# A change to a kernel

A Trainium2 kernel in raw Bass. Each change is traced through the code before it is run; then its result is given, and at the end why.

## The inputs

From the reference program:

~~~python
D_MODEL = 1024
BATCH = 1
SEQ = 128
DEPTH = 2
DEC_BATCH = 1
DEC_SEQ = 512
PAST_LEN = 128
GRID_W = 64
BLOCK = 128
WINDOW = 128
ATTN_HEADS = 8
KV_HEADS = 2
GROUP = ATTN_HEADS // KV_HEADS
HEAD_DIM = 64
D_ATTN = ATTN_HEADS * HEAD_DIM
D_ATTN_IN = D_ATTN + 2 * KV_HEADS * HEAD_DIM
RWKV_HEADS = 8
RWKV_HEAD_DIM = 64
D_RWKV = RWKV_HEADS * RWKV_HEAD_DIM
LORA_W = 64
LORA_A = 64
LORA_G = 128
D_RWKV_IN = 3 * D_RWKV + 2 * LORA_W + 2 * LORA_A + LORA_G
D_IN_AB = D_ATTN_IN + D_RWKV_IN
SHIFT_WIDTH = 3
ROPE_BASE = 10000.0
D_CONV = D_MODEL
CONV_WIDTH = 31
PEER_HEADS = 8
N_KEYS = 128
N_EXPERTS = N_KEYS * N_KEYS
D_QUERY = 256
PEER_TOPK = 16
N_EVEN = (DEPTH + 1) // 2
N_ODD = DEPTH // 2
RMS_EPS = 1e-6
LN_EPS = 1e-5
GN_EPS = 64e-5
kernel_name = 'hybrid_diffusion_prefix_trunk_step'
~~~

The reference program's inputs, by name, type and shape:

~~~text
x_prompt: float32 [1, 128, 1024]
x_sample: float32 [1, 512, 1024]
cache_k: float32 [1, 1, 128, 2, 64]
cache_v: float32 [1, 1, 128, 2, 64]
state_rwkv: float32 [1, 1, 2, 8, 64, 64]
c: float32 [1, 1024]
c_ctx: float32 [1024]
mod_w: float32 [2, 1024, 6144]
mod_b: float32 [2, 6144]
norm_g: float32 [2, 2, 1024]
ab_w_in: float32 [1, 1024, 2688]
ab_w_out: float32 [1, 1024, 1024]
ab_sink: float32 [1, 8]
ab_shift_w: float32 [1, 3, 1920]
ab_k_k: float32 [1, 512]
ab_k_a: float32 [1, 512]
ab_r_k: float32 [1, 512]
ab_w0: float32 [1, 2, 512]
ab_w2: float32 [1, 2, 64, 512]
ab_a0: float32 [1, 2, 512]
ab_a2: float32 [1, 2, 64, 512]
ab_g2: float32 [1, 128, 512]
ab_gn_g: float32 [1, 512]
ab_gn_b: float32 [1, 512]
cv_w_pw1: float32 [1, 1024, 2048]
cv_b_pw1: float32 [1, 2048]
cv_w_dw: float32 [1, 31, 1024]
cv_b_dw: float32 [1, 1024]
cv_ln_g: float32 [1, 1024]
cv_ln_b: float32 [1, 1024]
cv_w_pw2: float32 [1, 1024, 1024]
cv_b_pw2: float32 [1, 1024]
peer_w_q: float32 [2, 1024, 2048]
peer_keys: float32 [2, 2, 8, 128, 128]
peer_u: float32 [2, 16384, 1024]
peer_v: float32 [2, 16384, 1024]
final_g: float32 [1024]
~~~

## The kernel

This version passes the check below. Parts that the changes do not touch are left out, as marked.

~~~python
from contextlib import ExitStack
import numpy as np
import concourse.bass as bass
from concourse import mybir
F32 = mybir.dt.float32
U32 = mybir.dt.uint32
ALU = mybir.AluOpType
ACT = mybir.ActivationFunctionType
AXX = mybir.AxisListType.X
P = 128
D = 1024
KD = D // P
T_CTX, T_LAT = 128, 512
T = T_CTX + T_LAT
NT = T // P
DEPTH = 2
HEADS, KV, HD = 8, 2, 64
D_ATTN = HEADS * HD
D_AIN = D_ATTN + 2 * KV * HD
D_RW = 512
NCC = D_RW // P
# ... lines 22 to 24 left out
PH, NKEY, TOPK = 8, 128, 16
NEXP = NKEY * NKEY
GRID_W = 64
CH = 64
NEG = -1.0e30
LOW = -3.0e38
SQ = 384
# ... lines 32 to 100 left out
    def step(ins, wait=True):
# ... lines 102 to 107 left out
def phase_modulation(K):
    nc, io = K.nc, K.io
    NCH = 6 * D // 512
    RING = 4
    with ExitStack() as mem:
        sb = lambda n, s, d=F32: mem.enter_context(nc.sbuf_tensor(n, s, d))
# ... lines 114 to 117 left out
        rows = sb("mod_rows", [2, DEPTH, 6, D])
        normg = sb("mod_normg", [2, DEPTH, 2, D])
        ps = mem.enter_context(nc.psum_tensor("mod_ps", [P, 8, 512], F32))
# ... lines 121 to 125 left out
        with nc.Block() as block:
# ... lines 127 to 160 left out
            def _(dve):
# ... lines 162 to 164 left out
                for layer in range(DEPTH):
                    with dve.Fori(0, NCH // RING) as i:
                        for r in range(RING):
                            dve.wait_ge(chunk_done, i * RING + (layer * NCH + r + 1 + RING))
                            cols = bass.ds((i * RING + (layer * NCH + r)) * 512, 512)
# ... lines 170 to 177 left out
def phase_norm(K, layer, site, h, hT):
# ... lines 179 to 181 left out
    with ExitStack() as mem:
        sb = lambda n, s, d=F32: mem.enter_context(nc.sbuf_tensor(tag + n, s, d))
        rows = sb("rows", [P, 2, 2, D])
# ... lines 185 to 188 left out
        ps = mem.enter_context(nc.psum_tensor(tag + "ps", [P, 8, 512], F32))
        rows_in, squares, mean_done, root_done = K.sem(tag + "rows_in"), K.sem(tag + "squares"), K.sem(tag + "mean"), K.sem(tag + "root")
        rstd_done, scaled, h_done, turned, hT_done = (K.sem(tag + n) for n in ("rstd", "scaled", "h_done", "turned", "hT_done"))
        with nc.Block() as block:
# ... lines 193 to 222 left out
            def _(pe):
                for t in range(NT):
                    pe.wait_ge(h_done, t + 1)
                    for b in range(2):
# ... lines 227 to 229 left out
                        for k in range(4):
                            last = nc.tensor.transpose(ps[:, n % 8, k * P:(k + 1) * P], h[:, t, (4 * b + k) * P:(4 * b + k + 1) * P], ident[:])
                        last.then_inc(turned, 1)
def phase_experts(K, layer, h, hT, yacc):
# ... lines 234 to 236 left out
    R = 8
    G = TOPK
    PAIR = [0, 1, 2, 0, 1]
    QCHUNK = {0: 0, 2: 1}
    with ExitStack() as mem:
        sb = lambda n, s, d=F32: mem.enter_context(nc.sbuf_tensor(tag + n, s, d))
# ... lines 243 to 272 left out
        ps = mem.enter_context(nc.psum_tensor(tag + "ps", [P, 4, D], F32))
# ... lines 274 to 281 left out
        carried = K.sem(tag + "carried")
# ... lines 283 to 289 left out
        after = lambda hd, t: (hd + (t + 2) // NT, (t + 2) % NT)
        pair_of = lambda hd, a: 3 if not isinstance(hd, int) or hd > 1 else 3 - a
        with nc.Block() as block:
# ... lines 293 to 300 left out
            def _(pool):
# ... lines 302 to 326 left out
                def rows(hd):
# ... lines 328 to 345 left out
            def _(dve):
                def choosing(hd, t):
# ... lines 348 to 361 left out
                    V = nc.vector
# ... lines 363 to 431 left out
                def weigh(hd, t):
                    n = at(hd, t)
                    dve.wait_ge(gelu_ready, n + 1)
                    nc.vector.tensor_tensor(wgt[:, t, :], gelu[:, t, :], gate[:, bass.ds(n * G, G)], ALU.mult).then_inc(wgt_ready, 1)
# ... lines 436 to 451 left out
                dve.sem_inc(u_used, R)
# ... lines 453 to 470 left out
            def _(act):
# ... lines 472 to 484 left out
                def copy_queries(hd, a):
                    act.wait_ge(q_done, hd * 2 + (a + 3))
                    nc.scalar.copy(qT[:], ps[:, pair_of(hd, a), SQ:1024]).then_inc(q_copied, 1)
# ... lines 488 to 496 left out
                for b in range(4):
                    act.wait_ge(keys_turned, b + 1)
                    nc.scalar.copy(keysT[:, 4 * b:4 * b + 4, :].rearrange("p c n -> p (c n)"), ps[:, b, 0:512]).then_inc(keysT_done, 1)
# ... lines 500 to 511 left out
            def _(pe):
                def queries(hd, a):
# ... lines 514 to 519 left out
                    for k in range(KD):
                        nc.tensor.matmul(ps[:, b, SQ:512], wring[:, a, k, :], hT[:, k, 0:T_CTX], start=(k == 0), stop=(k == KD - 1))
                        last = nc.tensor.matmul(ps[:, b, 512:1024], wring[:, a, k, :], hT[:, k, T_CTX:T], start=(k == 0), stop=(k == KD - 1))
                    last.then_inc(q_done, 1)
                def score(hd, a):
                    pe.wait_ge(q_copied, hd * 2 + (a + 1))
                    for t in range(NT):
                        last = nc.tensor.matmul(ps[:, pair_of(hd, a), SQ + t * P:SQ + (t + 1) * P], qT[:, t * P:(t + 1) * P],
                                                keysT[:, bass.ds(hd * 2 + a, 1), :].rearrange("p a n -> p (a n)"), start=True, stop=True)
                    last.then_inc(s_done, 1)
# ... lines 530 to 542 left out
                pe.sem_inc(q_done, 2)
                pe.sem_inc(v_used, R)
                pe.wait_ge(keys_in, 16)
                for b in range(4):
                    for j in range(4):
                        c = 4 * b + j
                        last = nc.tensor.transpose(ps[:, b, j * P:(j + 1) * P], keys[:, (c % 2) * PH + c // 2, :], ident[:])
                    last.then_inc(keys_turned, 1)
# ... lines 551 to 560 left out
def phase_gate_add(K, layer, site, y, tag):
    nc = K.nc
    with ExitStack() as mem:
        rows = mem.enter_context(nc.sbuf_tensor(tag + "rows", [P, 2, D], F32))
        rows_in, gated, added = K.sem(tag + "rows_in"), K.sem(tag + "gated"), K.sem(tag + "added")
        with nc.Block() as block:
# ... lines 567 to 571 left out
            def _(dve):
                dve.wait_ge(rows_in, 32)
                nc.vector.tensor_tensor(y[:, 0, :], y[:, 0, :], rows[:, 0, :], ALU.mult).then_inc(gated, 1)
                nc.vector.tensor_tensor(y[:, 1:NT, :], y[:, 1:NT, :], rows[:, 1, :].unsqueeze(1).to_broadcast([P, NT - 1, D]), ALU.mult).then_inc(gated, 1)
# ... lines 576 to 581 left out
        sb = lambda n, s: mem.enter_context(nc.sbuf_tensor(f"peer{layer}_{n}", s, F32))
# ... lines 583 to 596 left out
def phase_vectors(K):
    nc, io = K.nc, K.io
    with ExitStack() as mem:
        rows = mem.enter_context(nc.sbuf_tensor("vec_rows", [P, 3, P], F32))
        ps = mem.enter_context(nc.psum_tensor("vec_ps", [P, 3, P], F32))
        rows_in, cleared, turned, copied = K.sem("vec_rows_in"), K.sem("vec_cleared"), K.sem("vec_turned"), K.sem("vec_copied")
        with nc.Block() as block:
            @block.sync
            def _(sp):
# ... lines 606 to 612 left out
                for j in range(2):
                    sp.dma_start(rows[0:TAP_ROWS, 1 + j, :], taps[j]).then_inc(rows_in, 16)
            @block.vector
            def _(dve):
                nc.vector.memset(rows[:], 0.0).then_inc(cleared, 1)
# ... lines 618 to 622 left out
            def _(pe):
                pe.wait_ge(rows_in, 16 * (len(VEC_ROWS) + 2))
                for j in range(3):
                    last = nc.tensor.transpose(ps[:, j, :], rows[:, j, :], K.ident[:])
                last.then_inc(turned, 1)
def phase_inproj(K, hT, qT, kT, vT, u):
# ... lines 629 to 633 left out
    with ExitStack() as mem:
        wring = mem.enter_context(nc.sbuf_tensor("in_wring", [P, RING, KD, P], F32))
        pad = mem.enter_context(nc.sbuf_tensor("in_pad", [P, RING, PAD], F32))
        ps = mem.enter_context(nc.psum_tensor("in_ps", [P, RING, 1024], F32))
# ... lines 638 to 641 left out
        with nc.Block() as block:
            @block.sync
            def _(sp):
# ... lines 645 to 652 left out
                with sp.Fori(0, (NB - NA) // RING) as i:
                    for r in range(RING):
                        sp.wait_ge(block_done, i * RING + (NA + r + 1))
                        sp.dma_start(wring[:, r], w[:, :, bass.ds(i * RING * P + (NA + r) * P, P)]).then_inc(w_in[r], 16)
            @block.tensor
            def _(pe):
                def project(r):
                    for k in range(KD):
                        nc.tensor.matmul(ps[:, r, SQ:512], wring[:, r, k, :], hT[:, k, 0:T_CTX], start=(k == 0), stop=(k == KD - 1))
                        last = nc.tensor.matmul(ps[:, r, 512:1024], wring[:, r, k, :], hT[:, k, T_CTX:T], start=(k == 0), stop=(k == KD - 1))
                    last.then_inc(block_done, 1)
                pe.sem_inc(block_done, RING)
# ... lines 665 to 674 left out
            def _(act):
                act.sem_inc(copied, RING)
# ... lines 677 to 680 left out
                with act.Fori(0, (NB - NA) // RING) as i:
                    for r in range(RING):
# ... lines 683 to 685 left out
                        nc.scalar.copy(pad[:, r, T_CTX + 3:T + 3], ps[:, r, 512:1024]).then_inc(copied, 1)
            @block.vector
            def _(dve):
                nc.vector.memset(pad[:], 0.0).then_inc(padded, RING)
                with dve.Fori(0, (NB - NA) // RING) as i:
                    for r in range(RING):
                        dve.wait_ge(copied, i * RING + (RING + NA + r + 1))
                        for tap in range(3):
                            for n, (c, width, start) in enumerate(segs):
                                dst = u[:, bass.ds(i * RING + r, 1), c:c + width].rearrange("p a t -> p (a t)")
                                src = pad[:, r, start + tap:start + tap + width]
# ... lines 697 to 704 left out
                        dve.sem_inc(padded, 1)
def phase_attention(K, qT, kT, vT, mixT):
    nc, io, ident = K.nc, K.io, K.ident
    with ExitStack() as mem:
        sb = lambda n, s, d=F32: mem.enter_context(nc.sbuf_tensor("at_" + n, s, d))
        rope, perm, mask = sb("rope", [P, 2, T_LAT]), sb("perm", [P, P]), sb("mask", [P, 7 * P])
# ... lines 711 to 716 left out
        ps_t = mem.enter_context(nc.psum_tensor("at_ps_t", [P, 2, 512], F32))
        ps_o = mem.enter_context(nc.psum_tensor("at_ps_o", [P, 2, 512], F32))
# ... lines 719 to 722 left out
        blocks = [(4, [0]), (4, [None, 1, 2]), (0, [None, 1, 2, 3]), (0, [None, 2, 3, 4]), (0, [None, 3, 4])]
        items = [(t, c, g) for t in range(NT) for c in range(4) for g in range(2)]
        with nc.Block() as block:
            @block.sync
            def _(sp):
# ... lines 728 to 731 left out
                sp.dma_start(mask[:], K.const["amask"]).then_inc(const_in, 16)
# ... lines 733 to 738 left out
            def _(pe):
                for n in range(NT + 1):
                    src = vT[:, n * P:(n + 1) * P] if n < NT else kT[:, 0:P]
                    last = nc.tensor.transpose(ps_t[:, n // 4, (n % 4) * P:(n % 4 + 1) * P], src, ident[:])
                    if n == 3:
                        last.then_inc(kv_turned, 1)
                pe.wait_ge(const_in, 96)
                nc.tensor.transpose(ps_t[:, 1, 2 * P:3 * P], kctx[:], ident[:]).then_inc(kv_turned, 1)
                for n in range(5):
                    if n >= 2:
                        pe.wait_ge(rot_step, 3 * (n - 1))
                    src = qT[:, n, T_CTX:T] if n < 4 else kT[:, T_CTX:T]
                    nc.tensor.matmul(ps_s[:, n % 2, :], perm[:], src, start=True, stop=True).then_inc(rot_done, 1)
                def scores(n):
# ... lines 753 to 755 left out
                    rows = slice(g * HD, (g + 1) * HD)
# ... lines 757 to 765 left out
                def turn(n):
# ... lines 767 to 769 left out
                    for b in range(len(blocks[items[n][0]][1])):
                        last = nc.tensor.transpose(ps_t[:, n % 2, b * P:(b + 1) * P], s[:, n % 2, b * P:(b + 1) * P], ident[:])
                    last.then_inc(p_turned, 1)
                def weigh(n):
# ... lines 774 to 778 left out
                    for b, kt in enumerate(tiles):
                        v = vctx[:, g * HD:(g + 1) * HD] if kt is None else kvtok[:, kt, g * HD:(g + 1) * HD]
                        last = nc.tensor.matmul(ps_o[g * HD:(g + 1) * HD, t % 2, c * P:(c + 1) * P], v, pT[:, n % 2, b * P:(b + 1) * P],
                                                start=(b == 0), stop=(b == len(tiles) - 1))
                    last.then_inc(o_done, 1)
# ... lines 784 to 794 left out
            def _(dve):
                dve.wait_ge(const_in, 96)
                for n in range(5):
# ... lines 798 to 806 left out
                    nc.vector.sem_inc(rot_step, 1)
# ... lines 808 to 827 left out
            def _(act):
                act.wait_ge(kv_turned, 1)
                nc.scalar.copy(kvtok[:, 0:4, :].rearrange("p t c -> p (t c)"), ps_t[:, 0, :]).then_inc(kv_copied, 1)
                act.wait_ge(kv_turned, 2)
                nc.scalar.copy(kvtok[:, 4:6, :].rearrange("p t c -> p (t c)"), ps_t[:, 1, 0:2 * P]).then_inc(kv_copied, 1)
                nc.scalar.copy(kcT[:], ps_t[:, 1, 2 * P:3 * P]).then_inc(kv_copied, 1)
                def copy_p(n):
                    width = len(blocks[items[n][0]][1]) * P
# ... lines 836 to 838 left out
                    nc.scalar.copy(pT[:, n % 2, 0:width], ps_t[:, n % 2, 0:width]).then_inc(p_copied, 1)
                def copy_o(t):
                    act.wait_ge(o_done, 8 * (t + 1))
                    nc.scalar.copy(mixT[:, 0:4, t * P:(t + 1) * P], ps_o[:, t % 2, :].rearrange("p (c q) -> p c q", c=4)).then_inc(o_copied, 1)
                N = len(items)
                for n in range(N):
                    t, c, g = items[n]
                    p, width = n % 2, len(blocks[t][1]) * P
# ... lines 847 to 858 left out
def phase_scan_prep(K, u, q1, q2, k1, k2, pc, mixT):
    nc, io = K.nc, K.io
    NCK = T // CH
    N = 2 * NCC
    with ExitStack() as mem:
        sb = lambda n, s, d=F32: mem.enter_context(nc.sbuf_tensor("sp_" + n, s, d))
        w2, a2, g2 = sb("w2", [P, D_RW]), sb("a2", [P, D_RW]), sb("g2", [P, D_RW])
        hsum, reset = sb("hsum", [P, P]), sb("reset", [P, T])
        oneka, rkh = sb("oneka", [P, NCC]), sb("rkh", [P, NCC])
        nrm, kt, ktsum = (sb(n, [P, T]) for n in ("nrm", "kt", "ktsum"))
        kh, a, ld, cs, ce, en = (sb(n, [P, 2, T]) for n in ("kh", "a", "ld", "cs", "ce", "en"))
        ps = mem.enter_context(nc.psum_tensor("sp_ps", [P, 4, 1024], F32))
        S = {n: K.sem("sp_" + n) for n in ("par_in", "own", "lora_done", "kk_done", "sq_done", "n2_done", "root_done",
                                           "z_done", "az_done", "sig_done", "a_done", "c_ready", "exps_done", "ops_done",
                                           "g_done", "g_copied", "bonus_prod", "bonus_sum", "bonus_read", "kh_done")}
        RATE = float(np.exp(-0.5))
        vcol = lambda name, j: K.vec[:, VEC[name] + j:VEC[name] + j + 1]
        with nc.Block() as block:
# ... lines 877 to 884 left out
            def _(pe):
                def gates(n):
                    cols, rows = slice(n // 2 * P, (n // 2 + 1) * P), slice(64 * (n % 2), 64 * (n % 2) + 64)
# ... lines 888 to 890 left out
                    mm640(nc, ps, 1, w2[rows, cols], u[rows, 12, :]).then_inc(S["z_done"], 1)
                    mm640(nc, ps, 2, a2[rows, cols], u[rows, 13, :]).then_inc(S["az_done"], 1)
# ... lines 893 to 903 left out
                for n in range(N):
# ... lines 905 to 907 left out
                    if d == 0:
                        if cc + 1 < NCC:
# ... lines 910 to 916 left out
                bonus(NCC - 1)
            @block.scalar
            def _(act):
# ... lines 920 to 938 left out
                for n in range(N):
# ... lines 940 to 945 left out
                    nc.scalar.activation(q2[:, d, cc, :], cs[:, p, :], ACT.Exp, scale=-RATE).then_inc(S["exps_done"], 1)
                    if d == 0:
                        if cc + 1 < NCC:
                            root(cc + 1)
                    else:
                        act.wait_ge(S["g_done"], cc + 1)
                        nc.scalar.copy(mixT[:, 4 + cc, :], ps[:, 3, SQ:1024]).then_inc(S["g_copied"], 1)
            @block.vector
            def _(dve):
# ... lines 955 to 964 left out
                def decays(n):
# ... lines 966 to 970 left out
                    else:
                        c3, e3 = (b[:, p, :].rearrange("p (n c) -> p n c", c=CH) for b in (cs, ce))
                        step(nc.vector.tensor_tensor(e3, c3[:, :, CH - 1:CH].to_broadcast([P, NCK, CH]), c3, ALU.subtract))
                        nc.vector.tensor_tensor(cs[:, p, :], ce[:, p, :], ld[:, p, :], ALU.add).then_inc(S["c_ready"], 1)
                def operands(n):
# ... lines 976 to 983 left out
                    last = CH - 1 if d == 0 else 0
                    step(nc.vector.tensor_copy(pc[:, :, d, cc], q2[:, d, cc, :].rearrange("p (n c) -> p n c", c=CH)[:, :, last]), False)
                    step(nc.vector.tensor_tensor(k1[:, d, cc, :], a[:, p, :], en[:, p, :], ALU.mult), False)
                    step(nc.vector.tensor_tensor(k2[:, d, cc, :], kd[:], en[:, p, :], ALU.mult), False)
                    step(nc.vector.tensor_tensor(q1[:, d, cc, :], kh[:, cc % 2, :], ce[:, p, :], ALU.mult))
                    nc.vector.tensor_tensor(q2[:, d, cc, :], q2[:, d, cc, :], r, ALU.mult).then_inc(S["ops_done"], 1)
# ... lines 990 to 993 left out
                step(nc.vector.tensor_scalar(oneka[:], K.vec[:, VEC["ab_k_a"]:VEC["ab_k_a"] + NCC], -1.0, 1.0, ALU.mult, ALU.add), False)
                step(nc.vector.tensor_scalar(rkh[:], K.vec[:, VEC["ab_r_k"]:VEC["ab_r_k"] + NCC], 0.5, None, ALU.mult))
                scaled_keys(0)
                dve.wait_ge(S["par_in"], 80)
                unit_keys(0)
                decays(0)
                for n in range(N):
                    cc, d = n // 2, n % 2
                    if cc + 1 < NCC:
                        if d == 0:
                            scaled_keys(cc + 1)
                        else:
                            unit_keys(cc + 1)
                    if n + 1 < N:
                        decays(n + 1)
                    operands(n)
                    if d == 0:
                        if cc:
                            bonus(cc - 1)
                    else:
                        dve.wait_ge(S["ops_done"], n + 1)
                        step(nc.vector.tensor_tensor(ktsum[:], ktsum[:], kt[:], ALU.add))
                        nc.vector.scalar_tensor_tensor(kt[:], ktsum[:], rkh[:, cc:cc + 1], rkv(cc)[0], ALU.mult, ALU.mult).then_inc(S["bonus_prod"], 1)
                bonus(NCC - 1)
def phase_scan(K, tag, first, chunks, u, q1, q2, k1, k2, pc, state_in, state_out):
# ... lines 1019 to 1036 stand in the diff
        state_ready, state_turned, state_sent = (K.sem(f"sc{tag}_" + n) for n in ("state_ready", "state_turned", "state_sent"))
        pool_done, pe_done, act_done, dve_done = ([K.sem(f"sc{tag}_{e}{g}") for g in range(G)] for e in ("pool", "pe", "act", "dve"))
        LM = (1 + LEVELS) * 2 * G * CH // 2
        masks_set = K.sem(f"sc{tag}_masks_set")
# ... lines 1041 to 1049 stand in the diff
        after_pool = lambda eng, g, i, k: eng.wait_ge(pool_done[g], i * POOL_N + (POOL_N + k))
        start = lambda g, i: i * CH + first if g == 0 else i * (-CH) + (first + (chunks - 1) * CH)
        number = lambda g, i: i + first // CH if g == 0 else i * -1 + (first // CH + chunks - 1)
        with nc.Block() as block:
            def state_rows(dram, d, e):
                return dram[0, 0, d].rearrange("(c e) v k -> e v c k", e=2)[e]
            @block.sync
            def _(sp):
                sp.dma_start(smask[:].rearrange("p a g c -> p (a g c)"), K.const["scanmask"]).then_inc(const_in, 16)
                for n, buf in enumerate((AA, BD)):
                    sp.dma_start(buf[:].rearrange("p g w c t -> p (g w c t)")[:, 0:LM], K.const["levmask"][:, n * LM:(n + 1) * LM]).then_inc(const_in, 16)
                sp.dma_start(eye[:], K.const["eye64"]).then_inc(const_in, 16)
                if state_in is not None:
                    for d in range(G):
                        for e in range(2):
                            sp.dma_start(Sn[64 * e:64 * e + 64, d], state_rows(state_in, d, e)).then_inc(const_in, 16)
                if state_out is not None:
                    sp.wait_ge(state_sent, 1)
                    for d in range(G):
                        for e in range(2):
                            sp.dma_start(state_rows(state_out, d, e), W[64 * e:64 * e + 64, d]).then_inc(state_done, 16)
                    sp.wait_ge(state_done, 64)
            N_CONST = 64 + (64 if state_in is not None else 0)
            @block.gpsimd
            def _(pool):
# ... lines 1075 to 1093 stand in the diff
                    if n_chunk is not None:
                        pe.sem_inc(carried, 1)
                    for c in range(NCC):
                        for e in range(2):
                            rows = slice(64 * e, 64 * e + 64)
                            for n, (l, m) in enumerate(terms):
# ... lines 1100 to 1105 stand in the diff
                    for g in range(G):
                        for c in range(NCC):
                            for e in range(2):
                                rows = slice(64 * e, 64 * e + 64)
                                last = nc.tensor.matmul(region(g, 0)[rows, c, :], Sn[rows, g, c, :], eye[rows], start=True, stop=True)
                    last.then_inc(state_turned, 1)
                for g in range(G):
                    pe.sem_inc(pe_done[g], PE_N)
                pe.wait_ge(state_ready, 1)
                with pe.Fori(0, chunks) as i:
# ... lines 1116 to 1131 stand in the diff
                    for g in range(G):
                        after_dve(pe, g, i, DVE_S)
                        heads(g, 4, (q1c, S), (BT, V))
                    for g in range(G):
                        after_act(pe, g, i, ACT_W + 1)
                        heads(g, 6, (XT, W))
                    for g in range(G):
                        after_act(pe, g, i, ACT_W + 2)
                        heads(g, 0, (S, q2c), (V, DT), (U, ET))
                        heads(g, 2, (k2T, V), (k1T, U), n_chunk=None)
                if state_out is not None:
                    for g in range(G):
                        pe.wait_ge(dve_done[g], DVE_N * (chunks + 1))
                        pe.wait_ge(act_done[g], ACT_N * (chunks + 1))
                        for c in range(NCC):
                            for e in range(2):
                                rows = slice(64 * e, 64 * e + 64)
                                last = nc.tensor.matmul(region(g, 0)[rows, c, :], S[rows, g, c, :], eye[rows], start=True, stop=True)
                    last.then_inc(state_turned, 1)
            @block.scalar
            def _(act):
                act.wait_ge(const_in, N_CONST)
                for g in range(G):
# ... lines 1155 to 1166 stand in the diff
                        nc.scalar.copy(W[:, g], region(g, 4)).then_inc(act_done[g], 1)
                    for g in range(G):
                        after_pe(act, g, i, PE_W + 2)
# ... lines 1170 to 1176 stand in the diff
                    nc.scalar.copy(W[:], ps[:, :, 0, 0]).then_inc(state_sent, 1)
            @block.vector
            def _(dve):
                dve.wait_ge(const_in, N_CONST)
# ... lines 1181 to 1187 stand in the diff
                    dve.wait_ge(state_turned, 1)
                    nc.vector.tensor_copy(S[:], ps[:, :, 0, 0]).then_inc(state_ready, 1)
                for g in range(G):
                    dve.sem_inc(dve_done[g], DVE_N)
# ... lines 1192 to 1222 stand in the diff
    with ExitStack() as mem:
        sb = lambda n, s, d=F32: mem.enter_context(nc.sbuf_tensor("so_" + n, s, d))
        hmean = sb("hmean", [P, P])
        y, sq, sd = sb("y", [P, NCC, T]), sb("sq", [P, NCC, T]), sb("sd", [P, NCC, T])
        ps = mem.enter_context(nc.psum_tensor("so_ps", [P, 4, 1024], F32))
        S = {n: K.sem("so_" + n) for n in ("hsum_in", "own", "mean_const", "y_done", "mean_done", "centred", "squared", "var_done", "root_done")}
        with nc.Block() as block:
            @block.sync
            def _(sp):
                sp.dma_start(hmean[:], K.const["headsum"]).then_inc(S["hsum_in"], 16)
            @block.tensor
            def _(pe):
                pe.wait_ge(S["mean_const"], 1)
                for cc in range(NCC):
                    pe.wait_ge(S["y_done"], cc + 1)
                    if cc >= 2:
                        pe.wait_ge(S["centred"], cc - 1)
                    mm640(nc, ps, cc % 2, hmean[:], y[:, cc, :]).then_inc(S["mean_done"], 1)
                for cc in range(NCC):
                    pe.wait_ge(S["squared"], cc + 1)
                    if cc >= 2:
                        pe.wait_ge(S["root_done"], cc - 1)
                    mm640(nc, ps, 2 + cc % 2, hmean[:], sq[:, cc, :]).then_inc(S["var_done"], 1)
            @block.scalar
            def _(act):
                for cc in range(NCC):
                    act.wait_ge(S["centred"], cc + 1)
                    nc.scalar.activation(sq[:, cc, :], y[:, cc, :], ACT.Square).then_inc(S["squared"], 1)
                for cc in range(NCC):
# ... lines 1252 to 1254 left out
            def _(dve):
# ... lines 1256 to 1258 left out
                for cc in range(NCC):
                    nc.vector.tensor_tensor(y[:, cc, :], q2[:, 0, cc, :], q2[:, 1, cc, :], ALU.add).then_inc(S["y_done"], 1)
                for cc in range(NCC):
                    dve.wait_ge(S["mean_done"], cc + 1)
                    nc.vector.tensor_tensor(y[:, cc, :], y[:, cc, :], ps[:, cc % 2, SQ:1024], ALU.subtract).then_inc(S["centred"], 1)
                for cc in range(NCC):
# ... lines 1265 to 1272 left out
def phase_outproj(K, tag, srcT, load_w, w_total, layer, bias=None):
    nc = K.nc
    with ExitStack() as mem:
        sb = lambda n, s, d=F32: mem.enter_context(nc.sbuf_tensor(tag + n, s, d))
        w = sb("w", [P, KD, D])
        rows = sb("rows", [P, 2, D])
        brow = sb("brow", [P, D])
        y = sb("y", [P, NT, D])
        ps = mem.enter_context(nc.psum_tensor(tag + "ps", [P, 4, D], F32))
        w_in, rows_in, y_done, own = (K.sem(tag + n) for n in ("w_in", "rows_in", "y_done", "own"))
        gated = K.sem(tag + "gated")
        with nc.Block() as block:
            @block.sync
            def _(sp):
                load_w(sp, w, w_in)
                for s in range(2):
                    load_row(sp, K, rows[:, s, :], s, layer, 2, rows_in)
                if bias is not None:
                    sp.dma_start(brow[:], bias.partition_broadcast(P)).then_inc(rows_in, 16)
            @block.tensor
            def _(pe):
                pe.wait_ge(w_in, w_total)
                for t in range(NT):
                    if t >= 4:
                        pe.wait_ge(gated, t - 3)
                    for half in range(2):
                        for k in range(KD):
                            last = nc.tensor.matmul(ps[:, t % 4, half * 512:(half + 1) * 512], srcT[:, k, t * P:(t + 1) * P],
                                                    w[:, k, half * 512:(half + 1) * 512], start=(k == 0), stop=(k == KD - 1))
                    last.then_inc(y_done, 1)
            @block.vector
            def _(dve):
                step = chain_on(dve, own)
                dve.wait_ge(rows_in, 32 if bias is None else 48)
                for t in range(NT):
                    dve.wait_ge(y_done, t + 1)
                    if bias is None:
                        nc.vector.tensor_tensor(y[:, t, :], ps[:, t % 4, :], rows[:, min(t, 1), :], ALU.mult).then_inc(gated, 1)
                        dve.wait_ge(gated, t + 1)
                    else:
                        nc.vector.tensor_tensor(y[:, t, :], ps[:, t % 4, :], brow[:], ALU.add).then_inc(gated, 1)
                        dve.wait_ge(gated, t + 1)
                        step(nc.vector.tensor_tensor(y[:, t, :], y[:, t, :], rows[:, min(t, 1), :], ALU.mult))
# ... lines 1316 to 1324 left out
def phase_mixer_even(K):
    nc = K.nc
    with ExitStack() as mem:
        sb = lambda s, n, shape: s.enter_context(nc.sbuf_tensor("ev_" + n, shape, F32))
        mixT = sb(mem, "mixT", [P, KD, T])
        with ExitStack() as mixing:
# ... lines 1331 to 1340 left out
            q1, q2, k1, k2 = (sb(mixing, n, [P, 2, NCC, T]) for n in ("q1", "q2", "k1", "k2"))
            pc = sb(mixing, "pc", [P, T // CH, 2, NCC])
            phase_scan_prep(K, u, q1, q2, k1, k2, pc, mixT)
            phase_scan(K, "p", 0, T_CTX // CH, u, q1, q2, k1, k2, pc, None, K.outs[4])
            phase_scan(K, "l", T_CTX, T_LAT // CH, u, q1, q2, k1, k2, pc, K.io["state_rwkv"], None)
            phase_scan_out(K, u, q2, mixT)
# ... lines 1347 to 1349 left out
def phase_glu(K, hT, glu):
    nc, io = K.nc, K.io
    RING = 2
    with ExitStack() as mem:
        wring = mem.enter_context(nc.sbuf_tensor("gl_wring", [P, RING, 2, KD, P], F32))
        sg = mem.enter_context(nc.sbuf_tensor("gl_sg", [P, RING, T], F32))
        ps = mem.enter_context(nc.psum_tensor("gl_ps", [P, 2 * RING, 1024], F32))
# ... lines 1357 to 1360 left out
        with nc.Block() as block:
            @block.sync
            def _(sp):
                with sp.Fori(0, KD // RING) as i:
                    for r in range(RING):
                        sp.wait_ge(block_done, i * RING + (r + 1))
                        for a in range(2):
                            sp.dma_start(wring[:, r, a], w[:, :, bass.ds(i * RING * P + (r * P + a * D), P)]).then_inc(w_in[r], 16)
            @block.tensor
            def _(pe):
                pe.sem_inc(block_done, RING)
                with pe.Fori(0, KD // RING) as i:
                    for r in range(RING):
                        pe.wait_ge(w_in[r], i * 32 + 32)
                        pe.wait_ge(glu_done, i * RING + (r + 1))
                        for a in range(2):
                            for k in range(KD):
                                nc.tensor.matmul(ps[:, 2 * r + a, SQ:512], wring[:, r, a, k, :], hT[:, k, 0:T_CTX], start=(k == 0), stop=(k == KD - 1))
                                last = nc.tensor.matmul(ps[:, 2 * r + a, 512:1024], wring[:, r, a, k, :], hT[:, k, T_CTX:T], start=(k == 0), stop=(k == KD - 1))
                        last.then_inc(block_done, 1)
            @block.scalar
            def _(act):
                with act.Fori(0, KD // RING) as i:
                    for r in range(RING):
                        act.wait_ge(block_done, i * RING + (RING + r + 1))
                        act.wait_ge(glu_done, i * RING + (r + 1))
                        nc.scalar.activation(sg[:, r, :], ps[:, 2 * r + 1, SQ:1024], ACT.Sigmoid,
                                             bias=K.vec[:, bass.ds(i * RING + (bias + KD + r), 1)]).then_inc(sig_done, 1)
            @block.vector
            def _(dve):
                nc.vector.memset(glu[:], 0.0).then_inc(glu_done, RING)
                dve.wait_ge(glu_done, RING)
                with dve.Fori(0, KD // RING) as i:
                    for r in range(RING):
                        dve.wait_ge(sig_done, i * RING + (r + 1))
                        for n, (c, width, start) in enumerate(CSEGS):
                            ins = nc.vector.scalar_tensor_tensor(
                                glu[:, bass.ds(i * RING + r, 1), start + PADC:start + PADC + width].rearrange("p a t -> p (a t)"),
                                ps[:, 2 * r, SQ + c:SQ + c + width], K.vec[:, bass.ds(i * RING + (bias + r), 1)], sg[:, r, c:c + width], ALU.add, ALU.mult)
                        ins.then_inc(glu_done, 1)
def phase_depthwise(K, glu, cv):
    nc = K.nc
    NPE, RING = 3, 8
    with ExitStack() as mem:
        diag = mem.enter_context(nc.sbuf_tensor("dw_diag", [P, RING, P], F32))
        ps = mem.enter_context(nc.psum_tensor("dw_ps", [P, NPE, 1024], F32))
        diag_ready, tap_done, block_out, own = (K.sem("dw_" + n) for n in ("diag_ready", "tap_done", "block_out", "own"))
        tap_col = lambda w, c: K.vec[:, VEC_DW + w * KD + c:VEC_DW + w * KD + c + 1]
        with nc.Block() as block:
# ... lines 1410 to 1431 left out
            def _(dve):
                with dve.Fori(0, KD - NPE) as i:
                    for w in range(CONVW):
                        for n, (c, width, start) in enumerate(CSEGS):
                            dst = cv[:, bass.ds(i + NPE, 1), c:c + width].rearrange("p a t -> p (a t)")
                            src = glu[:, bass.ds(i + NPE, 1), start + w:start + w + width].rearrange("p a t -> p (a t)")
# ... lines 1438 to 1444 left out
def phase_conv_norm(K, cv):
    nc = K.nc
    with ExitStack() as mem:
        sb = lambda n, s, d=F32: mem.enter_context(nc.sbuf_tensor("cn_" + n, s, d))
# ... lines 1449 to 1451 left out
        ps = mem.enter_context(nc.psum_tensor("cn_ps", [P, 2, 1024], F32))
        S = {n: K.sem("cn_" + n) for n in ("mean_const", "mean_done", "centred", "squared", "var_done", "root_done", "inverted", "scaled", "out")}
        with nc.Block() as block:
            @block.tensor
            def _(pe):
                pe.wait_ge(S["mean_const"], 1)
                for b, src, ready in ((0, cv, None), (1, sq, S["squared"])):
                    for k in range(KD):
# ... lines 1460 to 1462 left out
                        last = nc.tensor.matmul(ps[:, b, 512:1024], mean[:], src[:, k, T_CTX:T], start=(k == 0), stop=(k == KD - 1))
                    last.then_inc(S["mean_done"] if b == 0 else S["var_done"], 1)
# ... lines 1465 to 1493 left out
        sb = lambda s, n, shape: s.enter_context(nc.sbuf_tensor("od_" + n, shape, F32))
# ... lines 1495 to 1507 left out
        sb = lambda n, s: mem.enter_context(nc.sbuf_tensor("fin_" + n, s, F32))
# ... lines 1509 to 1548 left out
        sb = lambda n, s, d=F32: stack.enter_context(nc.sbuf_tensor(n, s, d))
# ... lines 1550 to 1589 left out
~~~

## The check

Each version is built for the chip and then run in the instruction-level simulator with its race detector on. The run must end, and the outputs must be finite and agree with the reference within bounds. A version can fail by a data race, a semaphore race, a deadlock, NaN or inf, wrong values, a read of memory that it has not written, or a refusal by the build. The simulator fills memory that was never written with NaN and refuses most reads of bytes that still belong to an earlier tile. The race detector takes semaphore waits and drains, with what follows from them, as order. Queue order serves between TensorE's matmuls and transposes, except in the row-tile case below; on another engine it does not order a compute instruction's write after an earlier compute instruction's read, whatever the distance. It also counts as data races, when nothing orders them, two engines on one PSUM bank and 32-partition quadrant, reads included; two matmuls from different row tiles of one tiling mode into one bank and quadrant; and two Pool instructions in which different Q7 cores both read or both write the same 16 partitions, the cores being counted from each operand's start partition. A wait on an engine's compute instruction covers its earlier compute instructions. Most reads of SBUF or PSUM bytes last written under another tensor's name are refused, padding included.

## Change 1, to the kernel above

~~~diff
--- before.py
+++ after.py
@@ -1019,18 +1019,23 @@
     nc = K.nc
     G = 2
     LEVELS = 5
-    PE_N, ACT_N, DVE_N, POOL_N = 8 + 3 * LEVELS - 1 + 4, 2 + LEVELS + 3, 5 + LEVELS + 2, 8
+    PE_N, ACT_N, DVE_N, POOL_N = 6 + 3 * LEVELS - 1 + 4, 3 + LEVELS + 3, 8 + LEVELS + 2, 10
     with ExitStack() as mem:
         sb = lambda n, s=(P, G, NCC, CH), d=F32: mem.enter_context(nc.sbuf_tensor(f"sc{tag}_{n}", list(s), d))
-        q1c, q2c, k1c, k2c, vc = sb("q1c"), sb("q2c"), sb("k1c"), sb("k2c"), sb("vc")
         pair = (P, G, 2, NCC, CH)
+        QQ, k1c = sb("QQ", pair), sb("k1c")
+        q1c, q2c = QQ[:, :, 0], QQ[:, :, 1]
+        blocks = (P, G, NCC, 2, CH)
+        q1b, k1b, k2b, vb = sb("q1b", blocks), sb("k1b", blocks), sb("k2b", blocks), sb("vb", blocks)
         AA, BD, XX = sb("AA", pair), sb("BD", pair), sb("XX", pair)
         A, AT, BT, DT, X, XT = (b[:, :, w] for b in (AA, BD, XX) for w in range(2))
-        ET, V, k1T, k2T = sb("ET"), sb("V"), sb("k1T"), sb("k2T")
-        M, W, U, S, Sn = sb("M"), sb("W"), sb("U"), sb("S"), sb("Sn")
+        ET, k1T, k2T = sb("ET"), sb("k1T"), sb("k2T")
+        M, U, S = sb("M"), sb("U"), sb("S")
+        W, Sn = A, M
         pcc = sb("pcc", (P, G, NCC))
-        eye = sb("eye", (P, CH))
-        smask = sb("smask", (P, 5, G, CH))
+        smask = u[:, 12, :].rearrange("p (a g c) -> p a g c", a=5, g=G)
+        eye = u[:, 13, 0:CH]
+        V = u[:, 14, 0:G * NCC * CH].rearrange("p (g c t) -> p g c t", g=G, c=NCC)
         lmask = sb("lmask", (P, 1 + LEVELS, 2, G, CH), mybir.dt.uint8)
         ps = mem.enter_context(nc.psum_tensor(f"sc{tag}_ps", [P, G, 4, 2, NCC, CH], F32))
         const_in = K.sem(f"sc{tag}_const_in")
@@ -1041,9 +1046,9 @@
         carried = K.sem(f"sc{tag}_carried")
         state_done = K.sem(f"sc{tag}_state_done")
         region = lambda g, r: ps[:, g, r // 2, r % 2]
-        PE_W = 8 + 3 * LEVELS - 1
-        ACT_W = 2 + LEVELS
-        DVE_S = 5 + LEVELS
+        PE_W = 6 + 3 * LEVELS - 1
+        ACT_W = 3 + LEVELS
+        DVE_S = 8 + LEVELS
         after_pe = lambda eng, g, i, k: eng.wait_ge(pe_done[g], i * PE_N + (PE_N + k))
         after_act = lambda eng, g, i, k: eng.wait_ge(act_done[g], i * ACT_N + (ACT_N + k))
         after_dve = lambda eng, g, i, k: eng.wait_ge(dve_done[g], i * DVE_N + (DVE_N + k))
@@ -1075,19 +1080,27 @@
                 pool.wait_ge(const_in, N_CONST)
                 for g in range(G):
                     pool.sem_inc(pool_done[g], POOL_N)
+                pool.wait_ge(masks_set, 6)
                 with pool.Fori(0, chunks) as i:
                     for g in range(G):
-                        cols, num = bass.ds(start(g, i), CH), number(g, i)
-                        after_pe(pool, g, i, -PE_N + PE_W + 3)
-                        nc.gpsimd.tensor_copy(k1c[:, g], k1[:, g, :, cols]).then_inc(pool_done[g], 1)
-                        nc.gpsimd.tensor_copy(k2c[:, g], k2[:, g, :, cols]).then_inc(pool_done[g], 1)
-                        nc.gpsimd.tensor_copy(q1c[:, g], q1[:, g, :, cols]).then_inc(pool_done[g], 1)
-                        nc.gpsimd.tensor_copy(q2c[:, g], q2[:, g, :, cols]).then_inc(pool_done[g], 1)
-                        nc.gpsimd.tensor_copy(vc[:, g], u[:, 8:12, cols]).then_inc(pool_done[g], 1)
+                        cols = bass.ds(start(g, i), CH)
+                        after_pe(pool, g, i, -PE_N + 6)
+                        for both in range(G):
+                            after_pool(pool, both, i, 0 if both >= g else 8)
+                        pool.sem_inc(carried, 1)
+                        for buf, src in ((vb, u[:, 8:12]), (k1b, k1[:, g]), (k2b, k2[:, g]), (q1b, q1[:, g])):
+                            for e in range(2):
+                                rows = slice(64 * e, 64 * e + 64)
+                                nc.gpsimd.tensor_copy(buf[rows, g, :, e, :], src[rows, :, cols]).then_inc(pool_done[g], 1)
+                    for g in range(G):
+                        for both in range(G):
+                            after_pool(pool, both, i, 8)
+                        pool.sem_inc(carried, 1)
+                        nc.gpsimd.tensor_copy(k1c[:, g], k1[:, g, :, bass.ds(start(g, i), CH)]).then_inc(pool_done[g], 1)
+                    for g in range(G):
                         after_dve(pool, g, i, 0)
-                        nc.gpsimd.tensor_copy(pcc[:, g], pc[:, bass.ds(num, 1), g, :].rearrange("p a c -> p (a c)")).then_inc(pool_done[g], 1)
-                        for buf in (X, XT):
-                            nc.gpsimd.tensor_copy(buf[:, g], eye[:].unsqueeze(1).to_broadcast([P, NCC, CH])).then_inc(pool_done[g], 1)
+                        pool.sem_inc(carried, 1)
+                        nc.gpsimd.tensor_copy(pcc[:, g], pc[:, bass.ds(number(g, i), 1), g, :].rearrange("p a c -> p (a c)")).then_inc(pool_done[g], 1)
             @block.tensor
             def _(pe):
                 def heads(g, r, *terms, n_chunk=0):
@@ -1100,6 +1113,11 @@
                                 last = nc.tensor.matmul(region(g, r)[rows, c, :], l[rows] if l is eye else l[rows, g, c, :],
                                                         m[rows] if m is eye else m[rows, g, c, :],
                                                         start=(n == 0), stop=(n == len(terms) - 1))
+                    last.then_inc(pe_done[g], 1)
+                def pairs(g, r, b, m):
+                    for c in range(NCC):
+                        last = nc.tensor.matmul(region(g, r)[:, c, :], b[:, g, c].rearrange("p e t -> p (e t)"),
+                                                m[:] if m is eye else m[:, g, c, :], start=True, stop=True)
                     last.then_inc(pe_done[g], 1)
                 pe.wait_ge(const_in, N_CONST)
                 if state_in is not None:
@@ -1116,16 +1134,23 @@
                     for g in range(G):
                         after_act(pe, g, i, 0)
                         after_dve(pe, g, i, 0)
-                        after_pool(pe, g, i, 5)
-                        heads(g, 0, (q1c, k1c))
-                        for r, term in enumerate(((k1c, q1c), (k2c, q1c), (k2c, q2c), (k1c, q2c), (vc, eye), (k1c, eye), (k2c, eye))):
-                            heads(g, 1 + r, term, n_chunk=None)
+                        after_pool(pe, g, i, 9)
+                        pe.sem_inc(carried, 1)
+                        for r, b, m in ((5, vb, eye), (6, k1b, eye), (7, k2b, eye), (4, q1b, k1c)):
+                            pairs(g, r, b, m)
+                        after_dve(pe, g, i, 2)
+                        pe.sem_inc(carried, 1)
+                        for bank, b in enumerate((k1b, k2b)):
+                            for c in range(NCC):
+                                last = nc.tensor.matmul(ps[:, g, bank, :, c, :], b[:, g, c].rearrange("p e t -> p (e t)"), QQ[:, g, :, c, :],
+                                                        start=True, stop=True)
+                            last.then_inc(pe_done[g], 1)
                     for l in range(LEVELS):
                         for g in range(G):
-                            after_dve(pe, g, i, 5 + l)
+                            after_dve(pe, g, i, 8 + l)
                             heads(g, 0, (AT, X))
                         for g in range(G):
-                            after_act(pe, g, i, 2 + l + 1)
+                            after_act(pe, g, i, 3 + l + 1)
                             heads(g, 3, (M, XT))
                             if l < LEVELS - 1:
                                 heads(g, 2, (XT, M), n_chunk=None)
@@ -1155,12 +1180,15 @@
                     act.sem_inc(act_done[g], ACT_N)
                 with act.Fori(0, chunks) as i:
                     for g in range(G):
+                        after_pe(act, g, i, -PE_N + PE_W + 2)
+                        nc.scalar.copy(XX[:, g], eye[:].unsqueeze(1).unsqueeze(1).to_broadcast([P, 2, NCC, CH])).then_inc(act_done[g], 1)
+                    for g in range(G):
                         for k, (buf, scale) in enumerate(((k1T, -1.0), (k2T, 1.0))):
-                            after_pe(act, g, i, 8)
+                            after_pe(act, g, i, 3)
                             nc.scalar.activation(buf[:, g], region(g, 6 + k), ACT.Copy, scale=scale).then_inc(act_done[g], 1)
                     for l in range(LEVELS):
                         for g in range(G):
-                            after_pe(act, g, i, 8 + 3 * l + 1)
+                            after_pe(act, g, i, 6 + 3 * l + 1)
                             nc.scalar.copy(M[:, g], region(g, 0)).then_inc(act_done[g], 1)
                     for g in range(G):
                         after_pe(act, g, i, PE_W + 1)
@@ -1170,7 +1198,7 @@
                         nc.scalar.copy(U[:, g], region(g, 6)).then_inc(act_done[g], 1)
                     for g in range(G):
                         after_pe(act, g, i, PE_W + 3)
-                        after_pool(act, g, i, 4)
+                        after_dve(act, g, i, 2)
                         nc.scalar.copy(q2[:, g, :, bass.ds(start(g, i), CH)], region(g, 0)).then_inc(act_done[g], 1)
                 if state_out is not None:
                     act.wait_ge(state_turned, 1)
@@ -1181,7 +1209,9 @@
                 for n, buf in enumerate((AA, BD)):
                     nc.vector.tensor_copy(lmask[:].rearrange("p l w g c -> p (l w g c)")[:, n * LM:(n + 1) * LM],
                                           buf[:].rearrange("p g w c t -> p (g w c t)")[:, 0:LM]).then_inc(masks_set, 1)
-                dve.wait_ge(masks_set, 2)
+                for buf in (q1b, k1b, k2b, vb):
+                    nc.vector.memset(buf[:], 0.0).then_inc(masks_set, 1)
+                dve.wait_ge(masks_set, 6)
                 if state_in is None:
                     nc.vector.memset(S[:], 0.0).then_inc(state_ready, 1)
                 else:
@@ -1192,31 +1222,40 @@
                 dve.wait_ge(state_ready, 1)
                 with dve.Fori(0, chunks) as i:
                     for g in range(G):
-                        both = lambda b: ps[:, g, b]
-                        for k, buf in enumerate((AA, BD)):
-                            after_pe(dve, g, i, 2 * k + 2)
-                            nc.vector.tensor_tensor(buf[:, g], both(k), smask[:, 2 * k:2 * k + 2, g].unsqueeze(2).to_broadcast([P, 2, NCC, CH]),
-                                                    ALU.mult).then_inc(dve_done[g], 1)
+                        after_pe(dve, g, i, -PE_N + PE_W + 3)
+                        dve.sem_inc(carried, 1)
+                        for buf, src in ((q1c, q1), (q2c, q2)):
+                            nc.vector.tensor_copy(buf[:, g], src[:, g, :, bass.ds(start(g, i), CH)]).then_inc(dve_done[g], 1)
+                    for g in range(G):
+                        mask = lambda k: smask[:, k, g].unsqueeze(1).to_broadcast([P, NCC, CH])
+                        after_pe(dve, g, i, 4)
+                        nc.vector.tensor_tensor(A[:, g], region(g, 4), mask(0), ALU.mult).then_inc(dve_done[g], 1)
+                        nc.vector.tensor_copy(V[:, g], region(g, 5)).then_inc(dve_done[g], 1)
+                        after_pe(dve, g, i, 5)
+                        nc.vector.tensor_tensor(AT[:, g], region(g, 0), mask(1), ALU.mult).then_inc(dve_done[g], 1)
+                        nc.vector.tensor_tensor(ET[:, g], region(g, 1), mask(4), ALU.mult).then_inc(dve_done[g], 1)
                         after_pe(dve, g, i, 6)
-                        nc.vector.tensor_tensor(ET[:, g], region(g, 4), smask[:, 4, g].unsqueeze(1).to_broadcast([P, NCC, CH]), ALU.mult).then_inc(dve_done[g], 1)
-                        nc.vector.tensor_copy(V[:, g], region(g, 5)).then_inc(dve_done[g], 1)
-                        after_pool(dve, g, i, 8)
-                        after_dve(dve, g, i, 1)
+                        nc.vector.tensor_tensor(BD[:, g], ps[:, g, 1], smask[:, 2:4, g].unsqueeze(2).to_broadcast([P, 2, NCC, CH]),
+                                                ALU.mult).then_inc(dve_done[g], 1)
+                        after_act(dve, g, i, 1)
+                        after_dve(dve, g, i, 5)
                         dve.sem_inc(carried, 1)
                         nc.vector.copy_predicated(XX[:, g], lmask[:, 0, :, g].unsqueeze(2).to_broadcast([P, 2, NCC, CH]), AA[:, g]).then_inc(dve_done[g], 1)
                     for l in range(LEVELS):
                         for g in range(G):
                             last = l == LEVELS - 1
-                            after_pe(dve, g, i, 8 + 3 * l + (2 if last else 3))
-                            after_dve(dve, g, i, 5 + l)
+                            after_pe(dve, g, i, 6 + 3 * l + (2 if last else 3))
+                            after_dve(dve, g, i, 8 + l)
                             dve.sem_inc(carried, 1)
-                            some = slice(1, 2) if last else slice(0, 2)
-                            nc.vector.copy_predicated(XX[:, g, some], lmask[:, l + 1, some, g].unsqueeze(2).to_broadcast([P, 2 - last, NCC, CH]),
-                                                      ps[:, g, 1, some]).then_inc(dve_done[g], 1)
+                            both = slice(1, 2) if last else slice(0, 2)
+                            nc.vector.copy_predicated(XX[:, g, both], lmask[:, l + 1, both, g].unsqueeze(2).to_broadcast([P, 2 - last, NCC, CH]),
+                                                      ps[:, g, 1, both]).then_inc(dve_done[g], 1)
                     for g in range(G):
                         after_pe(dve, g, i, PE_W + 4)
                         nc.vector.tensor_tensor(Sn[:, g], S[:, g], region(g, 2), ALU.add).then_inc(dve_done[g], 1)
                         after_dve(dve, g, i, DVE_S + 1)
+                        after_pool(dve, g, i, 10)
+                        dve.sem_inc(carried, 1)
                         nc.vector.tensor_tensor(S[:, g], Sn[:, g], pcc[:, g].unsqueeze(2).to_broadcast([P, NCC, CH]), ALU.mult).then_inc(dve_done[g], 1)
 def phase_scan_out(K, u, q2, mixT):
     nc = K.nc
~~~

### Trace

1. Hunks in order.
 - Constants: PE_N = 6+14+4 = 24, ACT_N = 11, DVE_N = 15, POOL_N = 10. Buffers: new QQ, q1b, k1b, k2b, vb; W becomes A, Sn becomes M; smask, eye and V become views of `u` at 12, 13 and 14.
 - PE_W = 20, ACT_W = 8, DVE_S = 13.
 - Pool: half-partition copies into the block buffers, then k1c, then pcc; X/XT seeding and the q1c/q2c copies leave Pool.
 - PE: new `pairs`; four of these per g, then two groups with N = 128.
 - ACT: seeds XX, indices shift, q2 waits on DVE 2.
 - DVE: four memsets (masks_set to 6), q1c/q2c copies, split masking, shifted levels, pool wait before S.

2. Counts per g and trip. PE: pairs 1 to 4, banks 5 and 6, levels 4×3+2 = 14 up to 20, then heads 4, 6, 0, 2 give 21 to 24. ACT: XX 1, k1T/k2T 2 and 3, M 4 to 8, W 9, U 10, q2 11. DVE: q1c/q2c 1 and 2, A 3, V 4, AT 5, ET 6, BD 7, predicated 8, levels 9 to 13, Sn 14, S 15. Pool: eight halves, k1c 9, pcc 10. Each total equals its constant. The last level's DVE wait is 6+12+2 = 20, which is right.

3. Are the new products the old ones? In `pairs`, b holds head e only at `[rows, g, :, e, :]` and zero elsewhere, so output row 64e+t sums only that head's 64 partitions. That is the old `l[rows].T @ m[rows]`. Region 4 is q1·k1, the old A, with mask 0. Bank 0 of k1b against QQ gives (k1,q1) = AT with mask 1 and (k1,q2) = ET with mask 4. Bank 1 of k2b gives BT and DT with masks 2 and 3. Regions 5, 6, 7 remain V, k1T, k2T. The eye stacks 64 rows twice, so `m[:]` with K = 128 also transposes both heads. The mapping holds.

4. Are the zeros there? `nc.vector.memset(buf[:], 0.0)` on four buffers brings masks_set to 2+4 = 6, and Pool has `pool.wait_ge(masks_set, 6)` before its first half copy. PE waits on Pool 9, so it inherits that order. Later trips rewrite only the diagonal blocks.

5. Pool cores. A half copy at start partition 64 is counted on cores 0 to 3, whereas the full-width k1c copy reaches partitions 64 to 127 from cores 4 to 7. Both read k1. The Trainium skill's GPSIMD engine reference says consecutive Pool instructions are no barrier between cores. Before k1c stands `after_pool(pool, both, i, 8)` for both g: trip 0 waits for 10+8 = 18 on each. Before the next trip's halves, g=0 waits offset 0 for both, at i=1 20, which includes pcc of both. For g=1 the waits are 18 on g=0 and 10 on g=1 at i=0. Among themselves the halves use one mapping. Closed by those waits.

6. Pool overwrites. Block buffers: `after_pe(pool, g, i, -PE_N + 6)` is 6 at i=0 (24 preset), 30 at i=1, meaning prior PE 6, the last reader of k1b/k2b. k1c's last reader is PE 4, covered. pcc waits DVE offset 0, so the prior S multiply is done; the new S waits Pool 10.

7. PSUM banks. Each (g, bank) holds 2×4×64 fp32 = 2 KiB. Does ACT read bank 3 while PE still writes it? The order is r = 5, 6, 7, 4, so after PE 3 bank 3 is finished and PE moves to bank 2, then 0 and 1. ACT `after_pe(act, g, i, 3)` is therefore safe. DVE reads bank 2 after PE 4, bank 0 after PE 5, bank 1 after PE 6; PE is each time already in another bank. The level products wait DVE 8, past every such read. Across trips PE waits ACT 0 and DVE 0, covering W (bank 2), U (3), q2 (0) and Sn (1). Every matmul in a bank here starts afresh, or accumulates within one region in consecutive terms, and no open group of another region is interleaved with it in the same quadrants. No conflict.

8. Row tiles. `pairs` is full height; `heads` keeps e=0 in quadrants 0 and 1 and e=1 in 2 and 3. Between a `heads` write and a `pairs` write to one bank stands an ACT or DVE read that PE waited for.

9. W = A. ACT writes W after PE 21; the last read of A is the DVE predicated copy 8, which PE waited for before its level products. The next trip's DVE write of A waits PE 4 of that trip, past PE 22 which read W. For the state output, `nc.scalar.copy(W[:], ...)` follows state_turned, which follows full DVE and ACT counts. The DMA reads under the AA name that ACT wrote.

10. Sn = M. DVE writes Sn after PE 24, past every M product. S reads Sn under `after_dve(dve, g, i, DVE_S + 1)`. ACT next writes M after PE 7 of the next trip, and PE 7 waited DVE 8 of that trip, past S. With state_in, the DMA fills M; PE reads it, and state_ready precedes the loop, hence precedes any M write.

11. XX. ACT seeds after prior PE 22, `heads(g, 6, (XT, W))`, the last reader of XT; DVE's predicated writes precede that through DVE_S. DVE waits `after_act(dve, g, i, 1)` before predication, and own count 5 covers A and AT.

12. q1c/q2c and q2. DVE rewrites them after prior PE 23, the last q2c reader. PE waits DVE 2 before reading QQ. ACT overwrites q2 columns only after `after_dve(act, g, i, 2)`. The two g use distinct first indices of q2.

13. Views of u. The rwkv input is 1920 wide, 15 blocks of 128, so 12 to 14 exist. smask needs 5×2×64 = 640 = T; V needs 512. Blocks 12 and 13 are read as `u[rows, 12, :]` and `u[rows, 13, :]` in the finished prep phase; the scan itself reads `u[:, 8:12]`. Both scan calls reload smask and eye, and N_CONST of 64 still counts four DMAs. V's rewrite waits PE 4, past prior PE 24. Lines 1265 to 1272 of the output phase are left out; no printed line reads blocks 12 to 14 later.

14. Deadlock and `carried`. PE trip i needs Pool 9 (needing prior PE 6), DVE 2 (needing prior PE 23 of both g) and prior ACT and DVE. Pool's pcc needs prior DVE and follows k1c; DVE's S needs pcc. No cycle for trip 0, a middle trip or the last. `carried` is only incremented in printed lines.

15. Legality and space. The PE operands are 128 by 128 stationary and 64 or 128 moving; ACT's broadcast of eye has four dims. Growth is 11 units of 2048 against 8, less 2816: 3328 bytes. The full total cannot be formed, but the growth is small.

16. Weighing. No fault was followed to a failure. The riskiest access is the mix of half and full-width Pool copies, closed by `after_pool(pool, both, i, 8)` and the offset-0 waits; next is M serving as Sn, closed by PE's wait on DVE 8. What remains is the unseen tail of the output phase and the space total. The forecast is a pass.

Verdict before the run: it passes the check (chance of passing: 87 in 100).

### Result

The version passed the check.

## Why change 1 passed

A near version failed with a data race:

~~~text
RaceCondition: Single-core race (core 0)
READ(scp_pcc) without proper synchronization with prior op WRITE(scp_pcc) which is Pool instruction #23, but this READ is only synchronized with Pool instructions through #22.
Prior Instruction I-2913 :  PL TensorCopy out=[dt.float32@scp_pcc_set:[[8, 128], [1, 4]]] in=[dt.float32@ev_pc_set:R[Pool_tmp_2918][[80, 128], [1, 4]]]  update:S[scp_pool0]++1
Current Instruction I-3728 : DVE TensorTensor wait:S[scp_dve0]>=R[DVE_tmp_3725] out=[dt.float32@scp_S_set:[[512, 128], [1, 256]]] in=[dt.float32@scp_M_set:[[512, 128], [1, 256]], dt.float32@scp_pcc_set:[[8, 128], [1, 4], [0, 64]]] op=AluOpType.mult  update:S[scp_dve0]++1
~~~

From that version to this one:

~~~diff
--- before.py
+++ after.py
@@ -1255,4 +1255,6 @@
                         nc.vector.tensor_tensor(Sn[:, g], S[:, g], region(g, 2), ALU.add).then_inc(dve_done[g], 1)
                         after_dve(dve, g, i, DVE_S + 1)
+                        after_pool(dve, g, i, 10)
+                        dve.sem_inc(carried, 1)
                         nc.vector.tensor_tensor(S[:, g], Sn[:, g], pcc[:, g].unsqueeze(2).to_broadcast([P, NCC, CH]), ALU.mult).then_inc(dve_done[g], 1)
 def phase_scan_out(K, u, q2, mixT):
~~~

The change moves the write of `pcc` to the end of Pool's work in a trip, and that is where it could most easily have broken. In the old kernel `pcc` was Pool's sixth counted copy per group. DVE's `after_pool(dve, g, i, 8)` before the first `copy_predicated` covered it long before S was formed. That wait is gone, since ACT now seeds XX.

PE's `after_pool(pe, g, i, 9)` carries order only through the `k1c` copy, Pool's ninth, while `pcc` is the tenth. Nothing on DVE's path through PE or ACT reaches it. The line that does is `after_pool(dve, g, i, 10)`, followed by `dve.sem_inc(carried, 1)`, directly before the S multiply.

The near version lacks exactly those two lines. Its message names the pair: Pool I-2913 writes `scp_pcc` and updates `scp_pool0`, and DVE I-3728 reads it with a wait on `scp_dve0` alone. The read is ordered after Pool instructions through #22, and the write is #23.

The deciding rule is that a read on another engine needs a semaphore wait that reaches its writer; the message reports a breach of it, and the Trainium skill's page "Trainium Architecture — The Big Picture" says the engines synchronize only through semaphores. The reverse direction, overwriting `pcc` in the next trip, is held by `after_dve(pool, g, i, 0)`. A chip run was not run.

The trace in hindsight. The forecast was right. Step 6 decided it with "the new S waits Pool 10", and step 2 supports it by counting `pcc` as Pool 10. Step 16 ranked the half and full-width Pool copies first rather than this wait, though both were closed by lines. Step 13 rested in part on the left-out tail of the output phase, and step 15 left the space total unformed; the pass settles both for the simulator and the build, and also the reuse of A as W and M as Sn.

To carry over. When a copy moves later in one engine's counted sequence and a wait that used to cover it is removed, recount its position and check that the reader's waits, direct or through other engines, reach that new number.
